# A change to a kernel

A Trainium2 kernel in raw Bass. Each change is traced through the code before it is run; then its result is given, and at the end why.

## The inputs

From the reference program:

~~~python
D_MODEL = 1024
BATCH = 1
SEQ = 256
DEPTH = 1
N_MEM = 256
EPS = 1e-6
GLA_HEADS = 4
GLA_DK = D_MODEL // (2 * GLA_HEADS)
GLA_DV = D_MODEL // GLA_HEADS
GLA_RANK = 16
GLA_GATE_NORM = 16.0
GLA_CHUNK = 64
DSA_HEADS = 8
DSA_KV_HEADS = 2
DSA_HD = D_MODEL // DSA_HEADS
IDX_HEADS = 8
IDX_DIM = 64
TOPK_MAX = 256
Q_BLOCK = 128
REL_BUCKETS = 32
REL_MAX_DIST = 128
X_HEADS = 4
X_HD = D_MODEL // X_HEADS
N_BRANCH = 3
SPLIT_SIZES = (
    GLA_HEADS * GLA_DK,
    GLA_HEADS * GLA_DK,
    GLA_HEADS * GLA_DV,
    GLA_RANK,
    GLA_HEADS * GLA_DV,
    DSA_HEADS * DSA_HD,
    DSA_KV_HEADS * DSA_HD,
    DSA_KV_HEADS * DSA_HD,
    IDX_HEADS * IDX_DIM,
    IDX_DIM,
    IDX_HEADS,
    DSA_HEADS * DSA_HD,
    X_HEADS * X_HD,
    X_HEADS * X_HD,
    N_BRANCH * D_MODEL,
)
W_IN_COLS = 11352
NORM_EPS = 1e-6
GDN_HEADS = 4
GDN_HEAD_DIM = 128
GDN_WIDTH = GDN_HEADS * GDN_HEAD_DIM
GDN_CONV = 4
GDN_CHUNK = 64
NSA_HEADS = 8
NSA_KV_GROUPS = 2
NSA_HEAD_DIM = 64
def setup_inputs(seed=0):
    out = dict(first_inputs(seed))
    for name, value in second_inputs(seed + 1).items():
        if name != "x":
            out[name + "_2"] = value
    return out
def setup_inputs(seed=0):
    import zlib
    import numpy as np
    out = dict(_drawn_inputs(seed))
    spreads = {}
    factors = {'g_mem': 8.0,
     'mix_norm_gain_2': 6.759,
     'gdn_out_norm_gain_2': 8.0,
     'cmp_pos_k_2': 64.0,
     'cmp_pos_v_2': 64.0,
     'ffn_norm_gain_2': 16.561,
     'b_gla_a': 4.151,
     'g_gla': 3.576}
    for name, (base, spread) in spreads.items():
        noise = np.random.default_rng([zlib.crc32(name.encode()), seed]).standard_normal(out[name].shape)
        drawn = base * np.exp(spread * noise) if base else spread * noise
        out[name] = jnp.asarray(drawn.astype(out[name].dtype))
    for name, factor in factors.items():
        out[name] = (out[name] * factor).astype(out[name].dtype)
    return out
~~~

## The kernel

This version passes the check below. Parts that the changes do not touch are left out, as marked.

~~~python
import itertools
import math
from contextlib import ExitStack
import numpy as np
import concourse.bass as bass
from concourse import mybir
D = 1024
S = 256
KT = D // 128
TT = S // 128
H1, DK, DV, RANK = 4, 128, 256, 16
CH = 64
# ... lines 13 to 27 left out
EPS = 1e-6
NSLOT = 5
NHI = 3
SBUF = 53200
SPLIT = (NSLOT + NHI) * 2048 + 2 * KT * S
# ... lines 33 to 35 left out
    at = 0
# ... lines 37 to 46 left out
    def put(name, value, rows=128):
        at, width = CONST[name]
# ... lines 49 to 100 left out
def build(nc, A, consts, out):
    F = mybir.dt.float32
# ... lines 103 to 106 left out
    mm = nc.tensor.matmul
    act = nc.scalar.activation
    stt = nc.vector.scalar_tensor_tensor
    tsc = nc.vector.tensor_scalar
    tt_ = nc.vector.tensor_tensor
    ctx = ExitStack()
    with ctx:
        signals = {}
        def signal(name):
            if name not in signals:
                signals[name] = ctx.enter_context(nc.semaphore(name))
            return signals[name]
        R = mybir.dt.float32r
        def rounded(name, at, shape):
            with ExitStack() as over:
                if at:
                    over.enter_context(nc.sbuf_tensor(f"under_{name}", [128, at], F))
                return over.enter_context(nc.sbuf_tensor(name, shape, R))
        HI_AT = NSLOT * 2048
        H_AT = HI_AT + NHI * 2048
        w_lo = rounded("w_lo", 0, [128, NSLOT, 2048])
        w_hi = rounded("w_hi", HI_AT, [128, NHI, 2048])
        h_both = rounded("h_both", H_AT, [128, 2, KT, S])
        h_hi, h_lo = h_both[:, 0, :, :], h_both[:, 1, :, :]
# ... lines 131 to 165 left out
        cv_at, ns_at, v_tok_at, z2_at = region(12 * S), region(8 * S), region(TT * S), region(4 * S)
        mb_at, egc_at = region(TT * D), region(4 * S)
        nA_at, qkT_at = region(1024), region(1024)
        oT_lo_at = region(1024)
        Tm_at, TmT_at, zst_at = region(1024), region(1024), region(1024)
        nAm_at = (region(1024), region(1024))
        kcT_at, vcn_at, w2v_at = region(16), region(128), region(64)
# ... lines 173 to 178 stand in the diff
        oT_lo = rounded("oT_lo", SPLIT + oT_lo_at, [128, 4, S])
        m2_hi, m2_lo = (rounded(n, SPLIT + at, [128, KT, S]) for n, at in (("m2_hi", nA_at), ("m2_lo", ns_at)))
        f_hi, f_lo = (rounded(n, SPLIT + at, [128, FT, S]) for n, at in (("f_hi", second_at), ("f_lo", second_at + FT * S)))
        g_fin_at = second_at + 2 * FT * S
        f_spare_at = g_fin_at + D
        f_scale_at = f_spare_at + 1024
        assert f_scale_at + 512 <= ARENA
        ring = ctx.enter_context(nc.sbuf_tensor("ring", [128, NSLOT, 2048], F))
        ctx.enter_context(nc.sbuf_tensor("under_arena", [128, SPLIT - HI_AT], F))
# ... lines 188 to 194 left out
        x_mid = nc.dram_tensor("x_mid_rows", (TT, 128, D), F, kind="Internal").ap()
        def flat(off, n, rows=128):
            assert off + n <= ARENA
            return arena[0:rows, off:off + n]
        def tiled(off, a, b):
            return flat(off, a * b).rearrange("p (a b) -> p a b", a=a)
        def const(name):
            a, w = CONST[name]
            if a < CONST["bucket"][0]:
                return flat(kept_at + a, w)
            if a < CONST["lev"][0]:
                return flat(first_at + a - CONST["bucket"][0], w)
            return flat(second_at + a - CONST["lev"][0], w)
        ident = const("ident")
        diag3 = const("diag3")
        xres, xn = tiled(xres_at, TT, D), tiled(xn_at, TT, D)
        stat = flat(stat_at, 128)
        mhalf = flat(half_at, 1)
        par = flat(par_at, 160)
        gain = {"x": par[:, 0:8], "m": par[:, 8:16], "y": par[:, 16:24], "f": par[:, 24:32]}
# ... lines 215 to 221 left out
        sumsq, rstd, neg_max, p_sum, p_inv, var = (stat[:, 16 * i:16 * i + 16] for i in range(6))
# ... lines 223 to 256 left out
        ma, mb = xn, tiled(mb_at, TT, D)
# ... lines 258 to 277 left out
        kcT, vcn = flat(kcT_at, 16), flat(vcn_at, 128, 16)
        w2k, w2v = flat(w2k_at, 64), flat(w2v_at, 64)
        pc = tiled(second_at + CONST["cos"][0] - CONST["lev"][0], TT, 128)
        g_fin = flat(g_fin_at, D)
        gate_sum = [flat(probT_at + 256 * i, 256) for i in range(4)]
# ... lines 283 to 288 stand in the diff
            return v[:, k0:k1 if k1 is not None else v.shape[1], :]
        def piece(w, c0, n, at=0, k0=0, k1=None):
            v = rows_of(w, k0, k1)
            return (v[:, :, c0:c0 + n], v.shape[1], at)
# ... lines 293 to 304 left out
        for half in range(2):
# ... lines 306 to 351 left out
        def unit_size(name):
            if name.startswith("bn"):
                return 2048
            pieces, width = units[name]
            return pieces[0][1] * width
# ... lines 357 to 360 left out
        order = []
        splits = []
        unit_used = {}
        loaded = {}
        splits_by = {}
        def full(name):
            n = turns[name]
            return bank_full[n % 8], n // 8 + 1
        def read(name):
            n = turns[name]
            return bank_read[n % 8], n // 8 + 1
        def bank_of(name):
            return banks[turns[name] % 8]
# ... lines 374 to 386 left out
        def _(pe):
            loads = [0] * NSLOT
            def open_bank(name, wait=True):
                n = len(turns)
                turns[name] = n
                if n >= 8 and wait:
                    pe.wait_ge(bank_read[n % 8], n // 8)
                return banks[n % 8]
            def done(name, ins):
                ins.then_inc(full(name)[0], 1)
                splits_by[name] = len(splits)
            parts = [0]
            def part_done(name, ins):
                ins.then_inc(signal("part_done"), 1)
                parts[0] += 1
                unit_used[name] = (signal("part_done"), parts[0])
# ... lines 403 to 412 left out
            def split_unit(name, width):
                i = load_here(name)
                splits.append(name)
                pe.wait_ge(signal("w_split"), len(splits))
                m = unit_size(name)
                return tuple(w.rearrange("p (k c) -> p k c", c=width)
                             for w in (w_hi[:, (len(splits) - 1) % NHI, 0:m], w_lo[:, i, 0:m]))
            def three(o, stationary, moving, start, stop):
                (ah, al), (bh, bl) = stationary, moving
                mm(o, ah, bh, start=start, stop=False, skip_group_check=True)
                mm(o, ah, bl, start=False, stop=False, skip_group_check=True)
                return mm(o, al, bh, start=False, stop=stop, skip_group_check=True)
            h_parts, m_parts = (h_hi, h_lo), (m_hi, m_lo)
            def project_channels(name, x):
                wh, wl = split_unit(name, 256)
# ... lines 428 to 435 left out
            def project_channels_aside(name, both, high):
                wh, wl = split_unit(name, 256)
                for bank_name in (name, name + "x"):
                    open_bank(bank_name)
                for c, bank_name in enumerate((name, name + "x")):
                    s, o = slice(128 * c, 128 * c + 128), bank_of(bank_name)
                    for i in range(KT):
                        mm(o[:, :], wh[:, i, s], both[:, :, i, :], start=i == 0, stop=False, skip_group_check=True)
                        ins = mm(o[:, 0:256], wl[:, i, s], high[:, i, :], start=False, stop=i == KT - 1,
                                 skip_group_check=True)
                    done(bank_name, ins)
                unit_used[name] = full(name + "x")
            def project_channels_by_parts(name, x):
                bank = open_bank(name)
                for part, k0 in (("a", 0), ("b", 4)):
                    wh, wl = split_unit(name + part, 256)
# ... lines 452 to 460 left out
            def project_tokens(name, x):
                wh, wl = split_unit(name, 256)
# ... lines 463 to 470 left out
            def tokens_part(title, unit_name, x, k0, k1, last, tag=None, pair_ready=None, between=None):
                wh, wl = split_unit(unit_name, 512)
                for t in range(TT):
                    s = slice(128 * t, 128 * t + 128)
                    o = bank_of(f"{title}{t}")[:, :]
                    for k in range(k0, k1):
                        if tag is not None and t == 0:
                            pe.wait_ge(*read(f"T{tag}{k // 2}"))
                        if pair_ready is not None and t == 0 and k % 2 == 0:
                            pe.wait_ge(signal(pair_ready), k // 2 + 1)
                        ins = three(o, (x[0][:, k, s], x[1][:, k, s]), (wh[:, k - k0, :], wl[:, k - k0, :]),
                                    k == 0, k == last)
                    if k1 - 1 == last:
                        done(f"{title}{t}", ins)
                        unit_used[unit_name] = full(f"{title}{t}")
                    elif t == TT - 1:
                        part_done(unit_name, ins)
                    if between is not None and t == 0:
                        between()
            def rows_projection(name, x, tag, last_rows, between=None):
# ... lines 491 to 495 left out
                tokens_part(f"{name}1", f"{name}1a", x, 0, 4, KT - 1)
                tokens_part(f"{name}0", f"{name}0b", x, 4, 8, KT - 1, tag)
                tokens_part(f"{name}1", f"{name}1b", x, 4, 8, KT - 1, between=between)
            def wide_tokens(title, x, between=None, tag=None):
                for t in range(TT):
                    open_bank(f"{title}{t}")
                tokens_part(title, title + "a", x, 0, 4, KT - 1, tag)
# ... lines 503 to 515 stand in the diff
                for _ in range(n):
                    mm(bank[:, :], tile, tile.unsqueeze(1).broadcast_to([128, 4, 128]), start=True, stop=True)
            def transpose_tokens(tag, src, fill=0):
                for j in range(4):
                    bank = open_bank(f"T{tag}{j}")
                    if j == 0:
                        identity_products(bank, fill)
                for t in range(TT):
                    pe.wait_ge(signal(f"scaled_{tag}"), t + 1)
                    for j in range(4):
                        for kk in range(2):
                            k = 2 * j + kk
                            ins = nc.tensor.transpose(bank_of(f"T{tag}{j}")[:, 256 * kk + 128 * t:256 * kk + 128 * t + 128],
                                                      src[:, t, 128 * k:128 * k + 128], ident)
                        if t == TT - 1:
                            done(f"T{tag}{j}", ins)
            bank = open_bank("par0")
            pe.wait_ge(signal("zeros"), 1)
            identity_products(bank, 3, zeros)
            pe.wait_ge(signal("ident_in"), 16)
            pe.wait_ge(signal("params0"), 16 * 6)
            done("par0", nc.tensor.transpose(bank[:, 0:38], par_rows[0][0:38, :], ident[0:38, 0:38]))
# ... lines 538 to 544 stand in the diff
            bank = open_bank("ik2")
            mm(bank[0:64, 0:256], ident[64:128, 64:128], smallT[64:128, :], start=True, stop=True)
            for t in range(TT):
                ins = nc.tensor.transpose(bank[:, 256 + 8 * t:264 + 8 * t], iwT[:, 128 * t:128 * t + 128],
                                          ident[32:40, 32:40])
# ... lines 550 to 726 left out
            for s, (kind, b, c) in enumerate(merge_slots):
# ... lines 728 to 731 left out
                def between():
# ... lines 733 to 735 left out
                        branch_ready(1, 4)
                    if s == 11:
                        transpose_wide("1", merged, (0, 1))
                wide_tokens(f"{kind}{b}{c}", h_parts if kind == "sg" else (y_hi[b], y_lo[b]), between)
# ... lines 740 to 749 stand in the diff
            bank = open_bank("gtok")
            for t in range(TT):
                ins = nc.tensor.transpose(bank[:, 56 * t:56 * t + 56], gateT[:, 128 * t:128 * t + 128], ident[0:56, 0:56])
            done("gtok", ins)
            project_channels("c1", h_parts)
            project_channels("c2", h_parts)
            pe.wait_ge(signal("consts2"), 16)
# ... lines 757 to 808 left out
            pe.wait_ge(signal("squares"), 4)
# ... lines 810 to 877 left out
            def nsa_logits(p):
# ... lines 879 to 881 left out
                for a, e, q0, k1 in ((0, 128, 0, 128), (128, 384, 128, 256)):
                    for g in range(2):
                        i, half = 2 * p + g, slice(64 * g, 64 * g + 64)
# ... lines 885 to 891 left out
            def nsa_out(r):
                bank = open_bank(f"no{r}")
                outs = [bank[64 * g:64 * g + 64, 0:256] for g in range(2)]
                for b in range(2):
                    for q in range(2):
                        for g in range(2):
# ... lines 898 to 901 left out
                            mm(outs[g][:, 128 * q:256], v_tok[:, q, v0:v0 + 64],
                               nprobT[i % 4][:, 256 * q:256 + 128 * q], start=b == 0 and q == 0, stop=False,
                               skip_group_check=True)
# ... lines 905 to 914 left out
            def gdn_chunk(c):
                t, r = c // 2, 64 * (c % 2)
                if c > 0:
                    pe.wait_ge(*read(f"gs{c - 1}"))
                    pe.wait_ge(*read("wt1"))
                    bank = open_bank(f"ws{c}")
                    for h in range(4):
                        ins = mm(bank[r:r + 64, 128 * h:128 * h + 128], wT[:, 8 * (c % 2) + 4 * t + h, :],
                                 gstate[c - 1][:, 128 * h:128 * h + 128], start=True, stop=True)
                    done(f"ws{c}", ins)
# ... lines 925 to 1018 left out
            def gdn_out():
# ... lines 1020 to 1022 left out
                for t in range(TT):
                    bank = open_bank(f"gd{t}")
                    for h, c in itertools.product(range(4), range(2)):
                        r = slice(64 * c, 64 * c + 64)
                        mm(bank[r, 128 * h:128 * h + 128], qkT[r, 4 * t + h, :], v_new[r, 4 * t + h, :],
                           start=h == 0, stop=False, skip_group_check=True)
                for t in range(TT):
                    for h in range(4):
                        for c in (2 * t, 2 * t + 1):
                            if c > 0:
                                r = 64 * (c % 2)
                                ins = mm(bank_of(f"gd{t}")[r:r + 64, 128 * h:128 * h + 128], egc[:, h, 64 * c:64 * c + 64],
# ... lines 1035 to 1048 stand in the diff
                tokens_part(f"{name}{c}", f"{name}{c}", x, 0, 4, 3, None, pair_ready, between)
            pe.wait_ge(*read("no3"))
            def gdn_transposes():
                pe.wait_ge(*read("gd1"))
# ... lines 1053 to 1087 left out
            def gate_up_part(j, half):
                name, k0 = f"gu{j}{half}", 0 if half == "a" else 4
                wh, wl = split_unit(name, 512)
                for k in range(k0, k0 + 4):
                    if j == 0:
                        pe.wait_ge(*read(f"Tf{k // 2}"))
                    for c in (0, 2, 3, 1):
# ... lines 1095 to 1098 left out
                        ins = mm(o[:, 0:256], wl[:, k - k0, w], h_hi[:, k, :], start=False, stop=k == KT - 1,
                                 skip_group_check=True)
# ... lines 1101 to 1132 left out
        def _(sp):
# ... lines 1134 to 1136 left out
            for i, name in enumerate(order):
# ... lines 1138 to 1151 left out
                else:
                    dst = ring[:, s, 0:unit_size(name)].rearrange("p (k c) -> p k c", c=width)
# ... lines 1154 to 1185 left out
                if name == "sg11b":
                    sp.wait_ge(*full("do3"))
                    sp.dma_start(g_post, A["g_post"].broadcast_to([128, D])).then_inc(signal("g_post_in"), 16)
                if name == "wo1b":
                    sp.wait_ge(*unit_used["bo11b"])
                    sp.dma_start(xres, A["x"][0].rearrange("(t p) d -> p t d", p=128)).then_inc(signal("x_again"), 16)
                    sp.dma_start(flat(second_at, NCONST - CONST["lev"][0]), consts[:, CONST["lev"][0]:NCONST])\
                      .then_inc(signal("consts2"), 16)
                if name == "c2":
                    sp.wait_ge(signal("x_mid"), 4)
                    sp.dma_start(x_mid.rearrange("t p d -> p t d"), xres).then_inc(signal("x_mid_out"), 16)
                if name == "w2o0a":
                    sp.wait_ge(*full("no3"))
                    sp.dma_start(xres, x_mid.rearrange("t p d -> p t d")).then_inc(signal("x_mid_back"), 16)
# ... lines 1200 to 1210 left out
            def step(ins):
                count[0] += 1
                ins.then_inc(signal(name), 1)
                eng.wait_ge(signal(name), count[0])
# ... lines 1215 to 1226 left out
        def _(sc):
# ... lines 1228 to 1234 left out
            def squares(tag, src, col, t, wait):
                sc.wait_ge(*wait)
                act(probT[:, 0:2, :].rearrange("p a b -> p (a b)"), src[:, t, :], ACT.Square,
                    accum_out=sumsq[:, col + t:col + t + 1]).then_inc(signal(f"sumsq_{tag}"), 1)
                sc.wait_ge(signal(f"sumsq_{tag}"), t + 1)
            square_count = {}
            def half_squares(tag, src, col, c, t):
                n = square_count[tag] = square_count.get(tag, 0) + 1
                i = col + 2 * c + t
                act(probT[:, c, :], src, ACT.Square, accum_out=sumsq[:, i:i + 1]).then_inc(signal(f"sumsq_{tag}"), 1)
                sc.wait_ge(signal(f"sumsq_{tag}"), n)
            high_count = [0]
            def highs(n):
                while high_count[0] < min(n, len(splits)):
                    k = high_count[0]
                    name = splits[k]
                    m = unit_size(name)
# ... lines 1252 to 1258 stand in the diff
                highs(splits_by[name] + 2)
                sc.wait_ge(*full(name))
            def bank_reader(name):
                return bank_read[turns[name] % 8]
            def copy(name, dst, src=None, scale=None, inc=None):
                bank_ready(name)
                src = bank_of(name)[:, :] if src is None else src
                act(dst, src, ACT.Copy, scale=1.0 if scale is None else scale).then_inc(inc or bank_reader(name), 1)
            def high_of_transposed(tag, hi, columns=range(4)):
                for j in columns:
                    sc.wait_ge(*full(f"T{tag}{j}"))
                    for kk in range(2):
                        k = 2 * j + kk
                        ins = act(hi[:, k, :], bank_of(f"T{tag}{j}")[:, 256 * kk:256 * kk + 256], ACT.Copy,
                                  scale=gain[tag][:, k:k + 1])
                    ins.then_inc(signal(f"high_{tag}"), 1)
# ... lines 1275 to 1281 left out
            def tanh(user, src, bank=None, wait=None, inc=None, n=512):
# ... lines 1283 to 1290 left out
                act(tnh[:, i % 2, 0:n], src, ACT.Tanh, scale=0.5).then_inc(inc or signal("tanh_done"), 1)
# ... lines 1292 to 1304 left out
            act(ikT[0], bank_of("ik2")[0:64, 0:256], ACT.Copy).then_inc(signal("ik2"), 1)
# ... lines 1306 to 1308 left out
            for i, name in enumerate(("is00", "is01", "is10", "is11", "is12", "is13")):
# ... lines 1310 to 1312 left out
                act(relu[:, i % 2, :], bank_of(name)[:, :], ACT.Relu).then_inc(bank_reader(name), 1)
# ... lines 1314 to 1392 left out
            def branch_high(b, j, src):
                act(pair(y_hi[b], j), pair(src, j), ACT.Copy).then_inc(signal(f"y{b}_high"), 1)
# ... lines 1395 to 1408 left out
            def high_of_rows(tag, hi, columns):
                for j in columns:
                    bank_ready(f"T{tag}{j}")
                    act(pair(hi, j), bank_of(f"T{tag}{j}")[:, :], ACT.Copy, scale=0.5).then_inc(signal(f"high_{tag}"), 1)
            highs(splits_by["zd3"] + 3)
            for s, (kind, b, c) in enumerate(merge_slots):
# ... lines 1415 to 1423 left out
                if 1 <= s <= DH:
                    i = s - 1
                    if i >= 3:
                        sc.wait_ge(*full(f"do{(i - 3) // 2}"))
                    sc.wait_ge(*full(f"dp{i}"))
                    act(probT[:, i % 3, 0:384], bank_of(f"dp{i}")[:, 0:384], ACT.Copy).then_inc(bank_reader(f"dp{i}"), 1)
# ... lines 1430 to 1436 left out
                    high_of_rows("1", mg_hi, (2, 3))
            for c in range(2):
                for t in range(TT):
                    if (c, t) == (0, 1):
# ... lines 1441 to 1453 stand in the diff
            for j in range(6):
                copy(f"c{j}", raw[:, 2 * j:2 * j + 2, 3:S + 3], bank_of(f"c{j}")[:, :].rearrange("p (a b) -> p a b", a=2))
                if j == 0:
                    bank_ready("gtok")
                    act(tok.rearrange("p a b -> p (a b)"), bank_of("gtok")[:, 0:112], ACT.Tanh, scale=0.5)\
# ... lines 1459 to 1463 left out
                if j == 2:
# ... lines 1465 to 1468 left out
                    act(cols[:, :, 8:12], gc[:, :, 4:8], ACT.Exp).then_inc(bank_reader("gc"), 1)
# ... lines 1470 to 1475 left out
            def square_of(j):
                sc.wait_ge(signal("silu_done"), j + 1)
                act(pair(sq, j), pair(cv, j), ACT.Square).then_inc(signal("squares"), 1)
# ... lines 1479 to 1486 left out
            act(nA, nA, ACT.Exp, scale=-1.0).then_inc(signal("d_exp"), 1)
# ... lines 1488 to 1493 left out
            def hidden_tanh():
# ... lines 1495 to 1497 left out
                act(pc[:, :, 0:30], hb, ACT.Tanh, scale=0.5).then_inc(signal("hid_tanh"), 1)
# ... lines 1499 to 1507 left out
            def level_copy(n):
                for t in range(TT):
                    copy(f"lz{n}{t}", zst[:, 4 * t:4 * t + 4, :].rearrange("p a b -> p (a b)"), bank_of(f"lz{n}{t}")[:, 0:256])
                if n > 1:
                    for t in range(TT):
# ... lines 1513 to 1523 stand in the diff
                    sc.wait_ge(*full(f"no{(i - 4) // 4}"))
                copy(f"np{i}", nprobT[i % 4], bank_of(f"np{i}")[:, 0:384])
            def compressed_copies():
                sc.wait_ge(signal("x_mid_out"), 16)
# ... lines 1528 to 1562 left out
            for t in range(TT):
                if t == 0:
                    sc.wait_ge(*full("xt51"))
                copy(f"u{t}", u_tok[:, 4 * t:4 * t + 4, :].rearrange("p a b -> p (a b)"))
# ... lines 1567 to 1574 stand in the diff
                for h in range(4):
                    ins = act(tnh[:, 0, 0:128], bank_of(f"gd{t}")[:, 128 * h:128 * h + 128], ACT.Square,
                              scale=a_cols[:, t, h:h + 1], accum_out=sumsq[:, 8 + 4 * t + h:9 + 4 * t + h])
                    if 4 * t + h < 7:
# ... lines 1579 to 1582 left out
            for j in range(2):
                sc.wait_ge(*read(f"gt{j}"))
                act(pair(z2_hi, j), pair(z2, j), ACT.Copy).then_inc(signal("z2_high"), 1)
# ... lines 1586 to 1593 left out
            def ffn_high(j):
                sc.wait_ge(signal("gated"), j + 1)
                act(pair(f_hi, j), prob[:, j % 2, :], ACT.Copy).then_inc(signal("f_high"), 1)
            def low_tokens(name, dst, j):
# ... lines 1598 to 1600 left out
                act(dst, bank_of(name)[:, 256:512], ACT.Copy).then_inc(signal("low_tokens"), 1)
# ... lines 1602 to 1616 left out
        def _(gp):
            step = stepper(gp, "pool_step")
            step(gp.memset(mhalf, -0.5))
            def rsqrt_mean(tag, col, n, width, count=1):
                gp.wait_ge(signal(f"sumsq_{tag}"), count)
                step(nc.gpsimd.tensor_scalar(var[:, col:col + n], sumsq[:, col:col + n], 1 / width, EPS, ALU.mult, ALU.add))
                nc.gpsimd.tensor_tensor(rstd[:, col:col + n], var[:, col:col + n], mhalf.broadcast_to([128, n]), ALU.pow)\
                    .then_inc(signal(f"rstd_{tag}"), 1)
            def rsqrt_first(tag, col, t, n):
                gp.wait_ge(signal(f"sumsq_{tag}"), n)
                step(nc.gpsimd.tensor_scalar(var[:, col + t:col + t + 1], sumsq[:, col + t:col + t + 1], 1 / D, EPS,
                                             ALU.mult, ALU.add))
            def rsqrt_second(tag, col, t, n):
                i = slice(col + 2 + t, col + 3 + t)
                gp.wait_ge(signal(f"sumsq_{tag}"), n)
                step(nc.gpsimd.tensor_scalar(var[:, i], sumsq[:, i], 1 / D, var[:, col + t:col + t + 1], ALU.mult, ALU.add))
                nc.gpsimd.tensor_tensor(rstd[:, i], var[:, i], mhalf, ALU.pow).then_inc(signal(f"rstd_{tag}"), 1)
# ... lines 1634 to 1637 left out
            gp.wait_ge(signal("relu_used"), 6)
            gp.memset(attT, 0.0).then_inc(signal("att_zero"), 1)
            for h in range(H1):
                rsqrt_mean("g", 8 + 2 * h, 2, DV, h + 1)
            def bias_and_pen(h):
                if h == 0:
                    gp.wait_ge(signal("toep_in"), 16 * DH)
                    gp.wait_ge(signal("pen_ready"), 1)
                if h >= 2:
                    gp.wait_ge(*read(f"dl{h - 2}"))
                nc.gpsimd.tensor_tensor(bias_pen[:, h % 2, 0:128], toep[:, h, 128:256], pen[:, 0:128], ALU.add)
                nc.gpsimd.tensor_tensor(bias_pen[:, h % 2, 128:384], toep[:, h, :], pen[:, 128:384], ALU.add)\
                    .then_inc(signal("bias_pen"), 1)
            for h in range(DH):
                bias_and_pen(h)
            rsqrt_first("wo", 4, 0, 1)
# ... lines 1654 to 1662 stand in the diff
            nc.gpsimd.memset(raw[:, :, 0:3], 0.0).then_inc(signal("conv_pad"), 1)
            gp.wait_ge(signal("egc"), 2)
            gp.wait_ge(signal("decay2"), 1)
            gp.wait_ge(signal("silu_done"), 2)
            nc.gpsimd.tensor_tensor(egc, egc, cv[:, 0:4, :], ALU.mult).then_inc(signal("q_decayed"), 1)
            gp.wait_ge(*read("ss"))
            nc.gpsimd.tensor_tensor(norm_cols, norm_cols, mhalf.broadcast_to([128, 16]), ALU.pow)\
                .then_inc(signal("norm_cols"), 1)
            def rope_cos(name, a, n):
                gp.wait_ge(*full(name))
# ... lines 1673 to 1677 left out
            def level_mask(n):
                if n >= 2:
                    gp.wait_ge(*full(f"lz{n - 2}1" if n > 2 else "t01"))
                    gp.wait_ge(signal("T_start"), 1)
                m = const("lev")[:, CH * n:CH * n + CH].unsqueeze(1).broadcast_to([128, 8, CH])
                nc.gpsimd.tensor_tensor(nAm[n % 2], nA, m, ALU.mult).then_inc(signal("level_mask"), 1)
            gp.wait_ge(signal("nA_ready"), 1)
# ... lines 1685 to 1687 left out
            gp.wait_ge(*read("qg1"))
# ... lines 1689 to 1699 left out
        def _(ve):
# ... lines 1701 to 1705 left out
            def reader(name):
                return bank_read[turns[name] % 8]
            low_count = [0]
            def lows(n):
# ... lines 1710 to 1718 stand in the diff
                lows(splits_by[name] + 2)
                ve.wait_ge(*full(name))
            def low_of_pair(b, j, src):
                ve.wait_ge(signal(f"y{b}_high"), j + 1)
                tt_(pair(y_lo[b], j), pair(src, j), pair(y_hi[b], j).bitcast(F), ALU.subtract)\
                    .then_inc(signal(f"y{b}_split"), 1)
            def low_of_rows(tag, lo, hi, columns):
                for j in columns:
                    ve.wait_ge(signal(f"high_{tag}"), j + 1)
                    stt(pair(lo, j), bank_of(f"T{tag}{j}")[:, :], 0.5, pair(hi, j).bitcast(F), ALU.mult, ALU.subtract)\
                        .then_inc(reader(f"T{tag}{j}"), 1)
            def rstd_of(tag, col, t):
                ve.wait_ge(signal(f"rstd_{tag}"), t + 1)
                return rstd[:, col + t:col + t + 1]
            def scale_tile(tag, dst, src, col, t):
                r = rstd_of(tag, col, t)
                tsc(dst[:, t, :], src[:, t, :], r, None, ALU.mult).then_inc(signal(f"scaled_{tag}"), 1)
# ... lines 1736 to 1738 left out
            def low_of_transposed(tag, lo, hi, columns=range(4)):
                for j in columns:
                    ve.wait_ge(signal(f"high_{tag}"), j + 1)
                    for kk in range(2):
                        k = 2 * j + kk
                        ins = stt(lo[:, k, :], bank_of(f"T{tag}{j}")[:, 256 * kk:256 * kk + 256], gain[tag][:, k:k + 1],
                                  hi[:, k, :].bitcast(F), ALU.mult, ALU.subtract)
                    ins.then_inc(reader(f"T{tag}{j}"), 1)
            def twice_silu(name, dst):
# ... lines 1748 to 1751 left out
                stt(dst, tnh[:, i % 2, :], 1.0, bank_of(name)[:, :], ALU.add, ALU.mult).then_inc(reader(name), 1)
            nc.vector.memset(zeros, 0.0).then_inc(signal("zeros"), 1)
            scale_tile("x", xn, xres, 0, 0)
            ve.wait_ge(*full("par0"))
# ... lines 1756 to 1915 left out
            def causal_scores(pre, i, scale, add):
                name = f"{pre}l{i}"
                bank_ready(name)
                rows, slots = causal_rows[pre]
# ... lines 1920 to 1926 left out
            def sparse_gate(j):
                ve.wait_ge(*full(f"do{j}"))
                stt(pair(zd, j), bank_of(f"do{j}")[:, :], 0.5, pair(zd, j), ALU.mult, ALU.mult).then_inc(reader(f"do{j}"), 1)
# ... lines 1930 to 1944 left out
            def merge(b, c):
                for t in range(TT):
                    name = f"bo{b}{c}{t}"
                    whole = merged[:, t, 512 * c:512 * c + 512]
                    dst = whole if b == 0 else relu[:, t, :]
                    ve.wait_ge(*full(name))
# ... lines 1951 to 1981 left out
            def wo_gain(c, t):
                s = slice(512 * c, 512 * c + 512)
                ve.wait_ge(signal("sumsq_wo"), 2 * c + t + 1)
                tt_(xn[:, t, s], bank_of(f"wo{c}{t}")[:, :], g_post[:, s], ALU.mult).then_inc(reader(f"wo{c}{t}"), 1)
            def x_in_the_middle(t):
                r = rstd_of("wo", 6, t)
                for c in range(2):
                    s = slice(512 * c, 512 * c + 512)
# ... lines 1990 to 2008 stand in the diff
                tt_(alpha, bank_of("gtok")[:, 0:112].rearrange("p (t c) -> p t c", t=TT)[:, :, 4:8],
                    dt_bias.unsqueeze(1).broadcast_to([128, TT, 4]), ALU.add).then_inc(reader("gtok"), 1)
                tsc(cols[:, :, 0:4], tok[:, :, 0:4], 0.5, 0.5, ALU.mult, ALU.add)
                step(tsc(gate_tok, tok[:, :, 32:56], 0.5, 0.5, ALU.mult, ALU.add))
                ve.wait_ge(signal("alpha_ln"), 1)
                step(tsc(alpha, alpha, 0.0, None, ALU.max))
# ... lines 2015 to 2017 left out
            def decays():
# ... lines 2019 to 2033 left out
                tsc(nA, nA, 0.0, None, ALU.max).then_inc(signal("d_min"), 1)
            def silu_of(j):
# ... lines 2036 to 2038 left out
                stt(pair(cv, j), tnh[:, i % 2, :], 1.0, pair(cv, j), ALU.add, ALU.mult).then_inc(signal("silu_done"), 1)
            ve.wait_ge(signal("conv_pad"), 1)
            ve.wait_ge(signal("consts2"), 16)
# ... lines 2042 to 2122 left out
            for kv in range(2):
                bank_ready(f"sh{kv}")
                for g in range(2):
                    for q in range(2):
                        r = slice(64 * q, 64 * q + 64)
                        t_ = bank_of(f"sh{kv}")[r, 256 * g:256 * g + 256].rearrange("p (n s) -> p s n", s=16)
                        dst = cblk[kv][r, :, 15 * g:15 * g + 15]
# ... lines 2130 to 2253 left out
            def nsa_branch(c, t):
                title = f"bn{c}{t}"
# ... lines 2256 to 2270 left out
            def gdn_branch(c, t):
                title = f"bg{c}{t}"
# ... lines 2273 to 2290 left out
            def add_residual(c, t):
                title = f"w2o{c}{t}"
# ... lines 2293 to 2371 left out
~~~

## The check

Each version is built for the chip and then run in the instruction-level simulator with its race detector on. The run must end, and the outputs must be finite and agree with the reference within bounds. A version can fail by a data race, a semaphore race, a deadlock, NaN or inf, wrong values, a read of memory that it has not written, or a refusal by the build. The simulator fills memory that was never written with NaN and refuses most reads of bytes that still belong to an earlier tile.

## Change 1, to the kernel above

~~~diff
--- before.py
+++ after.py
@@ -173,6 +173,7 @@
         for at in (xq_at, mk_at, mv_at, zg_at, zd_at, zx_at, gq_at, gv_at, raw_at, oT_lo_at, nAm_at[0], z2_at, nA_at, ns_at,
                    second_at, second_at + FT * S):
             assert at % 128 == 0
+        r_hi, r_lo = (rounded(n, SPLIT + at, [128, KT, S]) for n, at in (("r_hi", cv_at), ("r_lo", nA_at)))
         z2_hi = rounded("z2_hi", SPLIT + nAm_at[0], [128, 4, S])
         z2_lo = rounded("z2_lo", SPLIT + z2_at, [128, 4, S])
         oT_hi = rounded("oT_hi", SPLIT + raw_at + 2048, [128, 4, S])
@@ -283,6 +284,8 @@
         up_sum = [flat(f_spare_at + 256 * i, 256) for i in range(4)]
         gate_pair, up_pair = (tiled(at, 2, 512) for at in (probT_at, f_spare_at))
         scale_diag, scale_row = tiled(f_scale_at, TT, 128), flat(f_scale_at + 256, S)
+        scaled_rows = tiled(Tm_at, KT, S)
+        y_diag, y_row = tiled(zst_at, TT, 128), flat(zst_at + 256, S)
         w1, w2 = A["w_in"][0], A["w_in_2"][0]
         def rows_of(w, k0=0, k1=None):
             v = w.rearrange("(k p) c -> p k c", p=128)
@@ -503,13 +506,13 @@
                 if between is not None:
                     between()
                 tokens_part(title, title + "b", x, 4, 8, KT - 1, tag)
-            def high_parts_first(o, wh, wl, tag):
+            def high_parts_first(o, wh, wl, tag, low_ready):
                 for i in range(KT):
                     pe.wait_ge(signal(f"high_{tag}"), i // 2 + 1)
                     mm(o, wh[:, i, :], h_hi[:, i, :], start=i == 0, stop=False, skip_group_check=True)
                     mm(o, wl[:, i, :], h_hi[:, i, :], start=False, stop=False, skip_group_check=True)
                 for i in range(KT):
-                    pe.wait_ge(*read(f"T{tag}{i // 2}"))
+                    pe.wait_ge(*low_ready(i // 2))
                     ins = mm(o, wh[:, i, :], h_lo[:, i, :], start=False, stop=i == KT - 1, skip_group_check=True)
                 return ins
             def identity_products(bank, n, tile=ident):
@@ -538,7 +541,7 @@
             transpose_tokens("x", xn)
             wh, wl = split_unit("small", 128)
             bank = open_bank("small")
-            done("small", high_parts_first(bank[:, 0:256], wh, wl, "x"))
+            done("small", high_parts_first(bank[:, 0:256], wh, wl, "x", lambda j: read(f"Tx{j}")))
             unit_used["small"] = full("small")
             project_channels_by_parts("iq0", h_parts)
             pe.wait_ge(*read("small"))
@@ -740,10 +743,51 @@
                 if 2 <= s <= DH and s % 2 == 0:
                     sparse_out(s // 2 - 1)
             rows_projection("wo", (mg_hi, mg_lo), "1", lambda: transpose_wide("1", merged, (2, 3)))
-            transpose_tokens("y", xn, 4)
+            def transpose_middle(t):
+                for c in range(2):
+                    bank = open_bank(f"Ty{2 * t + c}")
+                    pe.wait_ge(signal("x_mid"), 2 * t + c + 1)
+                    for kk in range(4):
+                        k = 4 * c + kk
+                        ins = nc.tensor.transpose(bank[:, 128 * kk:128 * kk + 128], xres[:, t, 128 * k:128 * k + 128], ident)
+                    done(f"Ty{2 * t + c}", ins)
+            def middle_scales():
+                pe.wait_ge(signal("consts2"), 16)
+                pe.wait_ge(signal("y_diag"), 1)
+                bank = open_bank("yb")
+                done("yb", mm(bank[:, 0:256], const("ones").broadcast_to([128, 128]),
+                              y_diag.rearrange("p a b -> p (a b)"), start=True, stop=True))
+            def first_gate():
+                transpose_middle(0)
+                o = [open_bank(f"ma0{t}")[:, :] for t in range(TT)]
+                weights = []
+                for half in range(2):
+                    weights.append(split_unit(f"ma0{'ab'[half]}", 512))
+                    for k in range(4 * half, 4 * half + 4):
+                        wh, wl = (w[:, k % 4, :] for w in weights[half])
+                        pe.wait_ge(signal("high_raw"), k + 1)
+                        mm(o[0], r_hi[:, k, 0:128], wh, start=k == 0, stop=False, skip_group_check=True)
+                        mm(o[0], r_hi[:, k, 0:128], wl, start=False, stop=False, skip_group_check=True)
+                transpose_middle(1)
+                for k in range(KT):
+                    pe.wait_ge(signal("low_raw"), k + 1)
+                    ins = mm(o[0], r_lo[:, k, 0:128], weights[k // 4][0][:, k % 4, :], start=False, stop=k == KT - 1,
+                             skip_group_check=True)
+                done("ma00", ins)
+                for k in range(KT):
+                    if k == 4:
+                        part_done("ma0a", ins)
+                        middle_scales()
+                    pe.wait_ge(signal("low_raw"), KT + k + 1)
+                    ins = three(o[1], (r_hi[:, k, 128:256], r_lo[:, k, 128:256]),
+                                [w[:, k % 4, :] for w in weights[k // 4]], k == 0, k == KT - 1)
+                done("ma01", ins)
+                unit_used["ma0b"] = full("ma01")
+            first_gate()
+            wide_tokens("ma1", (r_hi, r_lo))
             wh, wl = split_unit("beta", 56)
             bank = open_bank("ba")
-            done("ba", high_parts_first(bank[0:56, 0:256], wh, wl, "y"))
+            done("ba", high_parts_first(bank[0:56, 0:256], wh, wl, "y", lambda j: (signal("split_y"), j + 1)))
             unit_used["beta"] = full("ba")
             project_channels("c0", h_parts)
             pe.wait_ge(*read("ba"))
@@ -1035,14 +1079,19 @@
                                          gstate[c - 1][:, 128 * h:128 * h + 128], start=False, stop=True,
                                          skip_group_check=True)
                     done(f"gd{t}", ins)
+            def gate_part(name, half, between=None):
+                if half == 0:
+                    for t in range(TT):
+                        open_bank(f"{name}{t}")
+                tokens_part(name, f"{name}{'ab'[half]}", h_parts, 4 * half, 4 * half + 4, KT - 1, between=between)
             gdn_state(0)
-            wide_tokens("ma0", h_parts, lambda: gdn_chunk(1))
+            gate_part("mb0", 0, lambda: gdn_chunk(1))
             gdn_state(1)
-            wide_tokens("ma1", h_parts, lambda: gdn_chunk(2))
+            gate_part("mb0", 1, lambda: gdn_chunk(2))
             gdn_state(2)
-            wide_tokens("mb0", h_parts, lambda: gdn_chunk(3))
+            gate_part("mb1", 0, lambda: gdn_chunk(3))
             gdn_out()
-            wide_tokens("mb1", h_parts)
+            gate_part("mb1", 1)
             def merge_part(name, c, x, pair_ready=None, between=None):
                 for t in range(TT):
                     open_bank(f"{name}{c}{t}")
@@ -1252,7 +1301,12 @@
                     sc.wait_ge(*loaded[name])
                     if k >= NHI:
                         sc.wait_ge(*unit_used[splits[k - NHI]])
-                    act(w_hi[:, k % NHI, 0:m], ring[:, order.index(name) % NSLOT, 0:m], ACT.Copy)\
+                    at = 0
+                    if name == "ma0b":
+                        at = m // 2
+                        act(w_hi[:, k % NHI, 0:at], ring[:, order.index(name) % NSLOT, 0:at], ACT.Copy)\
+                            .then_inc(signal("w_high_first"), 1)
+                    act(w_hi[:, k % NHI, at:m], ring[:, order.index(name) % NSLOT, at:m], ACT.Copy)\
                         .then_inc(signal("w_high"), 1)
                     high_count[0] += 1
             def bank_ready(name):
@@ -1441,13 +1495,39 @@
                         highs(splits_by["wo01"] + 3)
                     bank_ready(f"wo{c}{t}")
                     half_squares("wo", bank_of(f"wo{c}{t}")[:, :], 4, c, t)
-            squares("y", xres, 2, 0, (signal("x_mid"), 2))
-            square_count["y"] = 1
-            for c in range(2):
-                sc.wait_ge(signal("x_mid"), c + 3)
-                half_squares("y", xres[:, 1, 512 * c:512 * c + 512], 0, c, 1)
-            high_of_transposed("y", h_hi)
+            def high_of_middle(t):
+                for c in range(2):
+                    sc.wait_ge(*full(f"Ty{2 * t + c}"))
+                    for kk in range(4):
+                        k = 4 * c + kk
+                        act(r_hi[:, k, 128 * t:128 * t + 128], bank_of(f"Ty{2 * t + c}")[:, 128 * kk:128 * kk + 128], ACT.Copy,
+                            scale=gain["y"][:, k:k + 1]).then_inc(signal("high_raw"), 1)
+            def middle_gate(name, t):
+                sc.wait_ge(*full(f"{name}{t}"))
+                c = int(name[2])
+                act(ma[:, t, 512 * c:512 * c + 512], bank_of(f"{name}{t}")[:, :], ACT.Tanh, scale=rstd[:, 2 + t:3 + t])\
+                    .then_inc(bank_reader(f"{name}{t}"), 1)
+            high_of_middle(0)
+            for t in range(TT):
+                squares("y", xres, 2, t, (signal("x_mid"), 2 * t + 2))
+            high_of_middle(1)
+            highs(splits_by["ma00"] + 1)
+            for t in range(TT):
+                sc.wait_ge(signal("rstd_y"), t + 1)
+            middle_gate("ma0", 0)
+            sc.wait_ge(*full("yb"))
+            act(y_row, bank_of("yb")[:, 0:256], ACT.Copy).then_inc(bank_reader("yb"), 1)
+            highs(splits_by["ma00"] + 2)
+            middle_gate("ma0", 1)
+            for j in range(4):
+                sc.wait_ge(*read(f"Ty{2 + j // 2}"))
+                for k in (2 * j, 2 * j + 1):
+                    ins = act(h_hi[:, k, :], scaled_rows[:, k, :], ACT.Copy, scale=gain["y"][:, k:k + 1])
+                ins.then_inc(signal("high_y"), 1)
             step(act(a_pos, a_log, ACT.Exp))
+            highs(splits_by["ma10"] + 2)
+            for t in range(TT):
+                middle_gate("ma1", t)
             copy("ba", gateT, bank_of("ba")[0:56, 0:256])
             def conv_tanh(j):
                 tanh(f"conv{j}", pair(cv, j), wait=(signal("conv_done"), j + 1))
@@ -1513,11 +1593,11 @@
                         copy(f"tm{n}{t}", Tm[:, 4 * t:4 * t + 4, :].rearrange("p a b -> p (a b)"),
                              bank_of(f"tm{n}{t}")[:, 0:256])
             def merge_gate(name):
-                dst, c = (ma, mb)[name[1] == "b"], int(name[2])
+                c = int(name[2])
                 for t in range(TT):
                     title = f"{name}{t}"
                     bank_ready(title)
-                    act(dst[:, t, 512 * c:512 * c + 512], bank_of(title)[:, :], ACT.Tanh, scale=0.5)\
+                    act(mb[:, t, 512 * c:512 * c + 512], bank_of(title)[:, :], ACT.Tanh, scale=0.5)\
                         .then_inc(bank_reader(title), 1)
             def nsa_copy(i):
                 if i >= 4:
@@ -1567,8 +1647,6 @@
             for c in range(2):
                 copy(f"wt{c}", wT[:, 8 * c:8 * c + 8, :].rearrange("p a b -> p (a b)"))
             nsa_step(15)
-            merge_gate("ma0")
-            merge_gate("ma1")
             merge_gate("mb0")
             for t in range(TT):
                 bank_ready(f"gd{t}")
@@ -1654,9 +1732,11 @@
             rsqrt_first("wo", 4, 1, 2)
             rsqrt_second("wo", 4, 0, 3)
             rsqrt_second("wo", 4, 1, 4)
-            rsqrt_mean("y", 2, 1, D, 1)
-            rsqrt_first("y", 0, 1, 2)
-            rsqrt_second("y", 0, 1, 3)
+            for t in range(TT):
+                i = slice(2 + t, 3 + t)
+                gp.wait_ge(signal("sumsq_y"), t + 1)
+                step(nc.gpsimd.tensor_scalar(var[:, i], sumsq[:, i], 4 / D, 4 * EPS, ALU.mult, ALU.add))
+                nc.gpsimd.tensor_tensor(rstd[:, i], var[:, i], mhalf, ALU.pow).then_inc(signal("rstd_y"), 1)
             gp.wait_ge(signal("consts2"), 16)
             gp.dma_start(w2k, A["cmp_w2_k_2"][0]).then_inc(signal("w2_in"), 16)
             gp.dma_start(w2v, A["cmp_w2_v_2"][0]).then_inc(signal("w2_in"), 16)
@@ -1710,9 +1790,13 @@
                 while low_count[0] < min(n, len(splits)):
                     k = low_count[0]
                     name = splits[k]
-                    i, m = order.index(name) % NSLOT, unit_size(name)
+                    i, m, at = order.index(name) % NSLOT, unit_size(name), 0
+                    if name == "ma0b":
+                        at = m // 2
+                        ve.wait_ge(signal("w_high_first"), 1)
+                        tt_(w_lo[:, i, 0:at], ring[:, i, 0:at], w_hi[:, k % NHI, 0:at].bitcast(F), ALU.subtract)
                     ve.wait_ge(signal("w_high"), k + 1)
-                    tt_(w_lo[:, i, 0:m], ring[:, i, 0:m], w_hi[:, k % NHI, 0:m].bitcast(F), ALU.subtract)\
+                    tt_(w_lo[:, i, at:m], ring[:, i, at:m], w_hi[:, k % NHI, at:m].bitcast(F), ALU.subtract)\
                         .then_inc(signal("w_split"), 1)
                     low_count[0] += 1
             def bank_ready(name):
@@ -1990,19 +2074,44 @@
                     ve.wait_ge(*read(f"wo{c}{t}"))
                     stt(xres[:, t, s], xn[:, t, s], r, xres[:, t, s], ALU.mult, ALU.add).then_inc(signal("x_mid"), 1)
             ve.wait_ge(signal("g_post_in"), 16)
-            for t in range(TT):
-                bank_ready(f"wo0{t}")
-                wo_gain(0, t)
-            lows(splits_by["wo11"] + 2)
+            bank_ready("wo00")
+            wo_gain(0, 0)
+            lows(splits_by["wo01"] + 3)
+            ve.wait_ge(*full("wo01"))
+            wo_gain(0, 1)
             ve.wait_ge(signal("x_again"), 16)
             wo_gain(1, 0)
             x_in_the_middle(0)
             wo_gain(1, 1)
             x_in_the_middle(1)
-            ve.wait_ge(signal("x_mid"), 4)
-            scale_tile("y", xn, xres, 2, 0)
-            scale_tile("y", xn, xres, 2, 1)
-            low_of_transposed("y", h_lo, h_hi)
+            def low_of_middle(t):
+                for k in range(KT):
+                    s, at = slice(128 * t, 128 * t + 128), 128 * (k % 4)
+                    ve.wait_ge(signal("high_raw"), KT * t + k + 1)
+                    stt(r_lo[:, k, s], bank_of(f"Ty{2 * t + k // 4}")[:, at:at + 128], gain["y"][:, k:k + 1],
+                        r_hi[:, k, s].bitcast(F), ALU.mult, ALU.subtract).then_inc(signal("low_raw"), 1)
+            def scale_middle(t, c):
+                title, s = f"Ty{2 * t + c}", slice(128 * t, 128 * t + 128)
+                rows = bank_of(title)[:, :].rearrange("p (k c) -> p k c", k=4)
+                tt_(scaled_rows[:, 4 * c:4 * c + 4, s], rows, y_row[:, s].unsqueeze(1).broadcast_to([128, 4, 128]), ALU.mult)\
+                    .then_inc(reader(title), 1)
+            low_of_middle(0)
+            low_of_middle(1)
+            for t in range(TT):
+                ins = tsc(y_diag[:, t, :], ident, rstd_of("y", 2, t), 2.0, ALU.mult, ALU.mult)
+            ins.then_inc(signal("y_diag"), 1)
+            lows(splits_by["ma00"] + 1)
+            ve.wait_ge(*read("yb"))
+            for c in range(2):
+                for t in range(TT):
+                    scale_middle(t, c)
+            lows(splits_by["ma00"] + 2)
+            for j in range(4):
+                ve.wait_ge(signal("high_y"), j + 1)
+                for k in (2 * j, 2 * j + 1):
+                    ins = stt(h_lo[:, k, :], scaled_rows[:, k, :], gain["y"][:, k:k + 1], h_hi[:, k, :].bitcast(F),
+                              ALU.mult, ALU.subtract)
+                ins.then_inc(signal("split_y"), 1)
             def gates():
                 bank_ready("gtok")
                 ve.wait_ge(signal("tok_tanh"), 1)
~~~

### Trace

1. Hunks in order.
 - Layout: `r_hi` at `cv_at` and `r_lo` at `nA_at`, [128,8,256] f32r.
 - Views: `scaled_rows` at `Tm_at` (2048 words), `y_diag`/`y_row` at `zst_at` (512 words).
 - `high_parts_first` takes `low_ready`; the "small" call passes the old wait.
 - PE: `transpose_tokens("y")` becomes per-tile `Ty0..Ty3`, `first_gate`, `yb`, and `ma1` from `r_hi`/`r_lo`.
 - PE later: only `mb0`/`mb1` remain, as `gate_part`.
 - Scalar: `ma0b` high split in halves (`w_high_first`); new middle sequence; `merge_gate` only for `mb`.
 - Pool: `rstd_y` now 0.5/rms.
 - Vector: `ma0b` low in halves; new wo order; `low_of_middle`, `y_diag`, `scale_middle`, `split_y`.

2. Layout. `r_hi` needs 8*256 = 2048 words; `cv_at` has `region(12 * S)` = 3072. `r_lo` needs 2048; `nA_at` and `qkT_at` give 1024 + 1024, and `m2_hi` already has that shape there. `Tm_at` + `TmT_at` hold `scaled_rows`; 512 words fit in `zst_at`. What the region base overlays is left out. Later users of `cv` follow `full("c0")`, which PE signals after `ma1`, if the convolution waits on c0; those lines are left out.

3. Split numbering. With the wo units at a..a+3 (the first one's line is left out), `ma0a`=a+4, `ma0b`=a+5, `ma1a`=a+6, `ma1b`=a+7, `beta`=a+8, `c0`=a+9. `splits_by["wo01"]`=a+3, `["ma00"]`=a+6, `["ma10"]`=a+8.

4. Can `highs` block? At `wo01`, `highs(a+6)` reaches `ma0b`, which waits for `wo0b` used, `full("wo01")`; its own split is already done. `ma1a` waits for `wo1b`. `highs(splits_by["ma00"] + 2)` reaches `ma1b`, which needs `ma0a`: `part_done("ma0a", ins)` at k==4, before `yb`. `highs(a+10)` reaches `c0`, which needs `ma1a`'s part. All precede on PE. No cycle.

5. Halved `ma0b`: m=2048, at=1024. Vector subtracts [0:1024] after `w_high_first` 1 and [1024:2048] after `w_high` a+6. Scalar meanwhile reads only the second half of the ring, so writing `w_lo` in place over the first half is disjoint. The Trainium skill, on VectorE, describes its queue as strict FIFO, and the `w_split` increment is on the later instruction of that queue. Closed.

6. Banks, with Ty0 at turn x: Ty1 x+1, ma00 x+2, ma01 x+3, Ty2 x+4, Ty3 x+5, yb x+6, ma10 x+7, ma11 x+8, ba x+9. `ma11` needs Ty0 read, from `scale_middle(0,0)`, which needs `read("yb")`; `yb` was issued before. `ba` needs Ty1 read: same. Each turn gets one reader increment: Ty four by `scale_middle`, yb one, ma four by `middle_gate`.

7. PE/Scalar/Vector cycle? PE waits `x_mid` 1, 2, then `high_raw` 1..8, then `x_mid` 3, 4, then `low_raw` 1..8 and 9..16. Scalar gives `high_raw` 1..8 from Ty0/Ty1, then waits `x_mid` 4, which Vector reaches after `wo11` without PE's new work. Vector then serves `low_raw`. The rstd wait is met by Pool after `sumsq_y`. Closed.

8. Values. rstd = (4*mean + 4*EPS)^-0.5, half the true one. `middle_gate` uses it as tanh scale, matching the old 0.5. `y_diag` multiplies by 2.0; the ones product broadcasts the full rstd along partitions. `r_hi`, `h_hi` both carry `gain["y"]`. The low terms subtract correctly: low times high and high times low both appear in `first_gate`. Correct algebra.

9. The Ty banks: do two engines share one at once? Scalar, for t=0, c=0, reads bank Ty0 at columns 0:128, 128:256, 256:384, 384:512, each with `.then_inc(signal("high_raw"), 1)`. Vector waits only `ve.wait_ge(signal("high_raw"), KT * t + k + 1)`. For k=0 the value 1 releases Vector's `stt` on Ty0 [0:128] while Scalar is starting k=1 on Ty0 [128:256]. Nothing orders that pair. Middle trip: k=2 waits 3 while Scalar reads column block 3 of the same bank. Only k=3 and k=7 follow the last Scalar read of the bank. For t=1, k=0 waits 9 while Scalar goes on with Ty2 block 1.
 The Trainium skill's PSUM page says that ScalarE and VectorE reads in one bank and quadrant at the same time raise `PSUM_COLLISION`, disjoint columns included. Both operands span 128 partitions, so all quadrants meet.
 The old `high_of_transposed` put one increment after both halves of a bank, and `low_of_transposed` waited for it, so no such pair existed.

10. Other shared banks. `scale_middle` reads Ty after `low_of_middle` on the same engine, and by `read("yb")` Scalar has finished with Ty. `middle_gate("ma0", 0)` reads ma00 while PE writes ma01: different banks. `wo_gain` still waits `sumsq_wo` per bank. Closed.

11. `h_hi` is rewritten after `read(Ty{2 + j // 2})`; Vector's order (c0: t0, t1; c1: t0, t1) makes both token halves ready. `split_y` guards `h_lo` for `ba`. `ma` = `xn`: `wo_gain` data is last read before `x_mid` 4, which Scalar has waited on. Other users of `xn`'s bytes are left out.

12. The last printed `lows` before `gates` is a+8, so `beta` needs a later `lows`. `bank_ready("gtok")` supplies one; whether an earlier wait on c0 precedes it is left out. Not settled.

13. `gate_part` calls `gdn_chunk` between the two token tiles of a unit. A prefetch of two units there needs only the unit before it used, so no cycle. mb00, mb01, ws1, gs1, ws2, gs2, mb10, mb11 would put ws3 on mb00's bank, whose gate reads after `mb0b`. Closed as far as shown.

14. Weighing. Values, split counts and bank rotation hold. The one fault in printed lines is step 9: unordered Scalar and Vector reads of one PSUM bank, present in both tiles. Its uncertainty is whether the race detector counts two reads as a bank conflict. The possible stall of step 12 and the overlays of step 2 rank below. The forecast is a PSUM bank conflict on Ty0, with a pass as the near alternative.

Verdict before the run: it fails with a data race (chance of passing: 47 in 100).

### Result

The version failed with a data race.

~~~text
PsumBankConflict: PSUM bank conflict (core 0): DVE READ(bank3) and the earlier Activation READ(bank3) both use PSUM bank 3, partitions 0-31, and nothing orders them: the earlier instruction is Activation instruction #252 and engine DVE is only synchronized with Activation instructions through #249.
Prior Instruction I-6895 : ACT Activation out=[dt.float32r@r_hi_set+768:[[2048, 128], [1, 128]]] in=[dt.float32@bank3_set+384:[[512, 128], [1, 128]], 0, dt.float32@arena_set+9243:[[32720, 128], [1, 1]], 0] func=ActivationFunctionType.Copy  update:S[high_raw]++1
Current Instruction I-8481 : DVE TensorScalarPtr wait:S[high_raw]>=1 out=[dt.float32r@r_lo_set:[[2048, 128], [1, 128]]] in=[dt.float32@bank3_set:[[512, 128], [1, 128]], dt.float32@arena_set+9240:[[32720, 128], [1, 1]], dt.float32@r_hi_set:[[2048, 128], [1, 128]]] op0=AluOpType.mult reverse0=False op1=AluOpType.subtract reverse1=False apply_transpose=False is_tensor_scalar_addr=False is_scalar_tensor_tensor=True is_tensor_tensor_scan=False negate_second_output=False  update:S[low_raw]++1
~~~

## Trying a fix

Step 9: DVE's `stt`, released by `high_raw` 1, meets Activation #252, the `r_hi_set+768` read, in bank 3. Vector must wait for each bank's fourth Scalar read. Step 12 leaves open whether `beta` and `c0` are split before `gates`; a possible stall, so `lows` covers them.

~~~diff
--- before.py
+++ after.py
@@ -2088,5 +2088,5 @@
                 for k in range(KT):
                     s, at = slice(128 * t, 128 * t + 128), 128 * (k % 4)
-                    ve.wait_ge(signal("high_raw"), KT * t + k + 1)
+                    ve.wait_ge(signal("high_raw"), KT * t + 4 * (k // 4) + 4)
                     stt(r_lo[:, k, s], bank_of(f"Ty{2 * t + k // 4}")[:, at:at + 128], gain["y"][:, k:k + 1],
                         r_hi[:, k, s].bitcast(F), ALU.mult, ALU.subtract).then_inc(signal("low_raw"), 1)
@@ -2113,4 +2113,5 @@
                               ALU.mult, ALU.subtract)
                 ins.then_inc(signal("split_y"), 1)
+            lows(splits_by["ma10"] + 2)
             def gates():
                 bank_ready("gtok")
~~~

The waits become 4, 8, 12 and 16, so Scalar has finished a Ty bank before Vector reads it, and no Scalar read waits on those lows. The added `lows` reaches `c0`; its high part needs only `ma1a`, which PE finishes with splits already supplied. The counts should hold. The remaining risk is an overlay of `r_lo`, `scaled_rows` or `ma` with data used in left-out lines, which the first conflict could have hidden. Chance of passing: 66 in 100.

The patched version passed the check.

The pass confirms the per-bank waits, which cure the conflict and give up the overlap of both engines inside a bank; no chip ran it. The forecast's "no Scalar read waits on those lows" holds for Ty banks only: `middle_gate("ma0", 0)` waits for `full("ma00")`, which follows `low_raw` 8. The added `lows` rests on left-out lines and was not tested alone, so it proves no stall and may be needless order.

## Why change 1 failed

The deciding rule stands in the Trainium skill's PSUM page: two engines may not use one bank and quadrant at the same time, reads against reads and disjoint columns included. Before the change, `high_of_transposed` incremented once per bank, after its last read. On a chip, by that page, overlapping reads raise `PSUM_COLLISION` and mostly return wrong data; no chip run is shown.

The trace in hindsight. The forecast was right, and by the right cause: step 9 found the reported bank pair. Its doubt in step 14, "whether the race detector counts two reads as a bank conflict", is settled: it does.

Steps 2, 12 and 13 rested partly on left-out lines. The patched version passes with the overlays of step 2 and the order of step 13 unchanged, so these do no harm in the simulator. It adds a `lows` where step 12 saw a possible stall, so its pass does not tell whether that stall was real.

To carry over. When a per-bank signal is split into one increment per column block, check that each access of a second engine to the same PSUM bank and quadrant is still ordered against every access of the first engine there, reads included, not just against the one to the block it needs.
